# A change to a kernel

A Trainium2 kernel in raw Bass. Each change is traced through the code before it is run; then its result is given, and at the end why.

## The inputs

From the reference program:

~~~python
D_MODEL = 1024
BATCH = 1
SEQ = 256
DEPTH = 2
D_NSA = 512
D_LRU = 512
D_CONV = 512
D_MIX = D_NSA + D_LRU + D_CONV
HEAD_DIM = 64
N_HEADS = D_NSA // HEAD_DIM
N_KV = 2
N_REP = N_HEADS // N_KV
KV_W = N_KV * HEAD_DIM
L_CMP = 32
S_CMP = 16
CMP_HIDDEN = 256
L_SLC = 64
K_SEL = 16
WINDOW = 512
Q_BLOCK = 128
N_BRANCH = 3
ROPE_THETA = 10000.0
LRU_BLOCKS = 8
LRU_BLOCK_W = D_LRU // LRU_BLOCKS
LRU_CONV = 4
LRU_C = 8.0
CONV_K = 31
EPS = 1e-6
NEG = -1e30
FORCE = 1e4
COL_SIZES = (D_NSA, KV_W, KV_W, KV_W, KV_W, KV_W, KV_W, N_HEADS * N_BRANCH,
             D_NSA, D_LRU, D_LRU, D_CONV, D_CONV, D_CONV)
N_IN = D_NSA * 2 + KV_W * 6 + N_HEADS * N_BRANCH + D_LRU * 2 + D_CONV * 3
DEPTH_2 = 1
GRID_W = 64
CTX_LEN = 256
N_MOD = 6
MLA_HEADS = 4
MLA_Q_RANK = 256
MLA_KV_RANK = 128
MLA_NOPE = 128
MLA_ROPE = 64
MLA_V = 128
MLA_QK = MLA_NOPE + MLA_ROPE
ROPE_AXIS = MLA_ROPE // 2
ROPE_BASE = 10000.0
ML_HEADS = 4
ML_QK = 64
ML_V = 128
ML_CHUNK = 64
CONV_W = 3
PEER_HEADS = 8
def setup_inputs(seed=0):
    out = dict(first_inputs(seed))
    for name, value in second_inputs(seed + 1).items():
        if name != "x":
            out[name + "_2"] = value
    return out
def setup_inputs(seed=0):
    import zlib
    import numpy as np
    out = dict(_drawn_inputs(seed))
    spreads = {}
    factors = {'norm_g': 3.872,
     'b_gate': 8.0,
     'cmp_pos': 8.0,
     'lru_b_a': 8.0,
     'lru_b_i': 8.0,
     'conv_dw_b': 3.957,
     'conv_ln_g': 6.725,
     'conv_ln_b': 7.409,
     'final_g': 2.676,
     'b_ada_2': 5.685,
     'g_norm1_2': 8.0,
     'g_cq_2': 8.0,
     'g_ckv_2': 8.0,
     'g_qn_2': 8.0,
     'g_kn_2': 8.0,
     'b_igate_2': 64.0,
     'g_mlstm_2': 64.0,
     'g_norm2_2': 29.051}
    for name, (base, spread) in spreads.items():
        noise = np.random.default_rng([zlib.crc32(name.encode()), seed]).standard_normal(out[name].shape)
        drawn = base * np.exp(spread * noise) if base else spread * noise
        out[name] = __import__('jax').numpy.asarray(drawn.astype(out[name].dtype))
    for name, factor in factors.items():
        out[name] = (out[name] * factor).astype(out[name].dtype)
    return out
~~~

## The kernel

This version passes the check below. Parts that the changes do not touch are left out, as marked.

~~~python
from contextlib import ExitStack
import numpy as np
import concourse.bass as bass
from concourse import mybir
F32 = mybir.dt.float32
I32 = mybir.dt.int32
U32 = mybir.dt.uint32
ALU = mybir.AluOpType
ACT = mybir.ActivationFunctionType
AX = mybir.AxisListType
MUL, ADD, SUB, MAX, MIN = ALU.mult, ALU.add, ALU.subtract, ALU.max, ALU.min
P = 128
T = 256
NT = T // P
D = 1024
KT = D // P
# ... lines 17 to 32 left out
ML_H, ML_QK, ML_V = 4, 64, 128
# ... lines 34 to 39 left out
SIDE = 32
PEER_H, N_KEYS, TOPK = 8, 128, 16
SLOTS = PEER_H * TOPK
# ... lines 43 to 45 left out
def constants():
# ... lines 47 to 56 left out
    parts["cmp_one"] = ok.astype(float).reshape(P, -1)
    parts["blocks"] = (np.arange(P)[:, None] // CMP_PAD == np.arange(HEADS)[None]).astype(float)
    inv = (np.float32(10000.0) ** (-np.arange(0, HD, 2, dtype=np.float32) / np.float32(HD)))
    parts["inv_freq"] = np.broadcast_to(inv, (P, HD // 2))
    half = ROPE2 // 4
# ... lines 62 to 65 left out
    parts["fold"] = (np.arange(P)[:, None] % SIDE == np.arange(P)[None] % SIDE).astype(float)
    parts["iota"] = np.broadcast_to(np.arange(TOPK), (P, TOPK))
    at, where = 0, {}
# ... lines 69 to 72 left out
SIGNALS = {
    "x_normed_by_dve": ("rms_inverse", "xn_ready", "block_inverse", "block_normed", "scale1_ready", "m_inverse",
                        "x_mixed", "h2_normed", "x_scaled", "x_final", "h2_filled_by_dve"),
# ... lines 76 to 95 left out
class Events:
# ... lines 97 to 104 left out
    def tell(self, ins, name, *key, by=1):
        sem = self.sem(name)
        ins.then_inc(sem, by)
        if name.endswith("_emptied"):
            return sem, self.table[(name, *key)]
        count = SEMAPHORE.get(name, name)
        self.value[count] += by
        assert not key or (name, *key) not in self.table, (name, key)
        self.table[(name, *key)] = self.value[count]
        return sem, self.value[count]
    def at(self, name, *key):
        return self.sem(name), self.counted[(name, *key)] if self.counted else 1
# ... lines 117 to 119 left out
        self.newest, self.met = None, {}
    def wait_ge(self, sem, value):
        if self.met.get(sem.name, 0) < value:
            self.engine.wait_ge(sem, value)
            self.met[sem.name] = value
# ... lines 125 to 127 left out
    def mark(self, ins, tell=None):
# ... lines 129 to 135 left out
    def turn(self, out, a, ident, tell=None):
# ... lines 137 to 139 left out
class Vector(Runs):
    def tt(self, out, a, b, op, tell=None, settled=True):
        if settled:
            self.settle()
        return self.mark(self.engine.tensor_tensor(out, a, b, op), tell)
    def ts(self, out, a, s1, op0, s2=None, op1=None, tell=None, settled=True):
        if settled:
            self.settle()
        if s2 is None:
            return self.mark(self.engine.tensor_scalar(out, a, s1, None, op0), tell)
        return self.mark(self.engine.tensor_scalar(out, a, s1, s2, op0, op1), tell)
    def stt(self, out, a, s, b, op0, op1, tell=None, settled=True):
        if settled:
            self.settle()
        return self.mark(self.engine.scalar_tensor_tensor(out, a, s, b, op0, op1), tell)
    def copy(self, out, a, tell=None, settled=True):
        if settled:
            self.settle()
        return self.mark(self.engine.tensor_copy(out, a), tell)
    def inverse(self, out, a, tell=None):
        self.settle()
        return self.mark(self.engine.reciprocal(out, a), tell)
    def total(self, out, a, op, tell=None):
        self.settle()
        return self.mark(self.engine.tensor_reduce(out, a, AX.X, op), tell)
    def fill(self, out, value, tell=None):
        return self.mark(self.engine.memset(out, value), tell)
    def scan(self, out, a, b, init, op0, op1, tell=None, settled=True):
        if settled:
            self.settle()
        return self.mark(self.engine.tensor_tensor_scan(out, a, b, init, op0, op1), tell)
    def with_total(self, out, a, b, scale, init, op0, op1, total, tell=None):
        self.settle()
        return self.mark(self.engine.tensor_tensor_reduce(out, a, b, scale, init, op0, op1, total), tell)
class Scalar(Runs):
    def f(self, out, a, func, tell=None, settled=True, **kw):
        if settled:
            self.settle()
        return self.mark(self.engine.activation(out, a, func, **kw), tell)
    def copy(self, out, a, tell=None):
# ... lines 180 to 182 left out
    def tt(self, out, a, b, op, tell=None):
        self.settle()
        return self.mark(self.engine.tensor_tensor(out, a, b, op), tell)
    def copy(self, out, a, tell=None):
# ... lines 187 to 191 left out
class Banks:
    def __init__(self, events, pe, tiles):
        self.events, self.pe, self.tiles = events, pe, tiles
        self.turns, self.newest = [0] * len(tiles), -1
# ... lines 196 to 198 left out
    def take(self, *key):
# ... lines 200 to 204 left out
        self.events.table[("bank of", *key)] = bank
        self.events.table[(f"bank{bank}_emptied", *key)] = self.turns[bank]
        return self.tiles[bank]
    def leave(self, bank):
        self.pe.wait_ge(self.events.sem(f"bank{bank}_emptied"), self.turns[bank])
    def where(self, key):
        return self.events.table[("bank of", *key)]
    def tile(self, *key):
        return self.tiles[self.where(key)]
    def filled(self, *key):
        return (f"bank{self.where(key)}_filled", *key)
    def emptied(self, *key):
        return (f"bank{self.where(key)}_emptied", *key)
class Core:
    def __init__(self, nc, counted):
        self.nc = nc
        ev = self.events = Events(nc, counted)
        self.at = ev.at
# ... lines 223 to 226 left out
        self.sp = Sync(ev, nc.sync, "sp_done")
        tiles = [nc.alloc_psum_tensor(f"bank{i}", [P, 512], F32)[:] for i in range(8)]
        self.banks = Banks(ev, self.pe, tiles)
        self.held = tiles[4:]
    def full(self, *key):
        return self.at(*self.banks.filled(*key))
    def taken(self, *key):
        return self.at(*self.banks.emptied(*key))
# ... lines 235 to 246 left out
def first_memory(nc, stack, cond):
# ... lines 248 to 250 left out
    for name, shape in (
            ("hT", [P, KT, T]), ("xn", [P, NT, D]), ("fa", [P, FT, T]), ("fb", [P, FT, T]), ("fc", [P, FT, T]),
# ... lines 253 to 278 left out
LAYER_WEIGHTS = (
# ... lines 280 to 284 left out
    ("out2", (1, 0), ("out12", 1, 1), 4, D), ("adaA", (3, 1), ("ada", 0), KT, 512), ("out1", (2, 3), ("out12", 1, 1), 4, D),
    ("adaB", (3, 1), ("ada", 1), KT, 512), ("out0", (0, 2), ("out0", 1, 1), 4, D), ("adaC", (3, 1), ("ada", 2), KT, 512),
# ... lines 287 to 291 left out
def weight(m, l, name):
# ... lines 293 to 295 left out
    return view, (f"weights{buffer}_in", l, name)
# ... lines 297 to 315 left out
    for half in range(2):
# ... lines 317 to 321 left out
def kept_busy(c, K, bank, *widths):
    for width in widths:
        c.pe.mm(bank[:, 0:width], K["ident"], K["wide"][:, 0:width])
# ... lines 325 to 346 left out
    act.f(root, inverse, ACT.Sqrt, tell=("block_root", name, tt))
def block_normed(c, block, x, name, tt):
# ... lines 349 to 351 left out
    mean_inverse(dve, inverse, total, D, ("block_inverse", name, tt))
# ... lines 353 to 357 left out
        src, to = (block["ctx"], block["ctx"]) if name == "ctx" else (x, block["xn"])
# ... lines 359 to 361 left out
    for half in range(2):
# ... lines 363 to 373 left out
def block_filled(c, block, name, tt):
    dve, cond = c.dve, c.cond
    to, a = (block["hT_ctx"], 1) if name == "ctx" else (block["hT"], 0)
    for half in range(2):
        dve.wait_ge(*c.full("blockT", name, tt, half))
        for k in range(4):
            kt = 4 * half + k
            dve.ts(to[:, kt, tt * P:tt * P + P], c.banks.tile("blockT", name, tt, half)[:, k * P:k * P + P],
                   cond["scale1"][:, a, kt:kt + 1], MUL, cond["mod"][:, kt, a:a + 1], ADD, settled=False,
# ... lines 383 to 390 left out
def block_loads(c, block, A):
    c.sp.wait_ge(*c.taken("pw", DEPTH - 1, 2))
    c.sp.load(block["ctx"], A["ctx_2"].rearrange("b (t p) d -> p (b t) d", p=P), "ctx_in", 0)
    c.sp.load(block["fin_g"], A["final_g"].rearrange("(o n) -> o n", o=1).to_broadcast([P, D]), "fin_g_in", 0)
def first_tensor(c, m, block, K, l):
    pe, at, take, filled = c.pe, c.at, c.banks.take, c.banks.filled
    ident, hT, mixT, cond = K["ident"], m["hT"], m["mixT"], m["cond"]
    qT, kT, vr, S, PT, O = m["qT"], m["kT"], m["vr"], m["S"], m["PT"], c.held
    def by_feature(name, ch):
        view, landed = weight(m, l, name)
# ... lines 401 to 406 left out
    def by_token(name, tt, n=WIDE, l=l):
        view, landed = weight(m, l, name)
# ... lines 409 to 471 left out
    def compress(b):
        view, landed = weight(m, l, f"cmp{b}")
# ... lines 474 to 483 left out
        for half in range(2):
# ... lines 485 to 497 left out
        for half in range(2):
# ... lines 499 to 502 left out
        banks = [take("scores", l, u + g) for g in range(KV)]
# ... lines 504 to 509 left out
        banks = [take("c_scores", l, u, g) for g in range(KV)]
# ... lines 511 to 557 left out
    def pointwise(ch):
        view, landed = weight(m, l, "pw2")
        bank = take("pw", l, ch)
        if ch == 0:
            kept_busy(c, K, bank, 256)
# ... lines 563 to 568 left out
    def mix_out(key, parts, tt, n):
        bank = take(key, l, tt, n)
        for i in parts:
            view, landed = weight(m, l, f"out{i}")
            pe.wait_ge(*at(*landed))
            for k in range(4):
                pe.mm(bank[:, :], mixT[:, 4 * i + k, tt * P:tt * P + P], view[:, k, n * 512:n * 512 + 512],
                      start=(i, k) == (parts[0], 0), stop=(i, k) == (parts[-1], 3),
                      tell=filled(key, l, tt, n) if (i, k) == (parts[-1], 3) else None)
    def modulation(j):
        view, landed = weight(m, l, "ada" + "ABCD"[j])
# ... lines 580 to 586 left out
    def modulation_turned(j):
        bank = take("mod", l, j)
        kept_busy(c, K, bank, *((256, 256) if j == 3 else (256,)))
# ... lines 590 to 631 left out
    for step in range(STEPS):
        if step in (4, 16):
            kept_busy(c, K, O[0], 512 if step == 4 else 256)
# ... lines 635 to 640 left out
        if step == 3:
            kept_busy(c, K, O[0], 512, 256)
        if step == 4:
            kept_busy(c, K, O[0], 512, 512, 512)
# ... lines 645 to 659 left out
        if step == X_TURNED_AT:
            kept_busy(c, K, O[0], 512)
# ... lines 662 to 679 left out
def load_weights(c, m, A, l, name):
    sp = c.sp
# ... lines 682 to 689 left out
    view, landed = weight(m, l, name)
    sp.load(view.rearrange("p k n -> p (k n)"), src, *landed)
def load_condition(c, m, A):
    sp, rows = c.sp, m["cond"]["rows"]
# ... lines 694 to 698 left out
def load_rows(c, m, A, l):
    sp, rows, one = c.sp, m["rows"], slice(l, l + 1)
# ... lines 701 to 711 left out
def load_small(c, m, A, l):
    sp, at, one = c.sp, c.at, slice(l, l + 1)
# ... lines 714 to 730 left out
    sp, at = c.sp, c.at
# ... lines 732 to 776 left out
    dve.inverse(out, out, tell=tell)
def first_vector_start(c, m, K):
    dve, at = c.dve, c.at
# ... lines 780 to 782 left out
def positions_vector(c, m, K):
    dve, at = c.dve, c.at
# ... lines 785 to 789 left out
    part2 = float(np.float32(np.round((two_pi - part1) * 2**21) / 2**21))
# ... lines 791 to 793 left out
    for tt in range(NT):
# ... lines 795 to 803 left out
def x_normed(c, m, x, l, tt):
    dve, small = c.dve, m["small"]
    dve.wait_ge(*c.at("x_squares", l, tt))
    mean_inverse(dve, small[:, 2 + tt:3 + tt], small[:, tt:tt + 1], D, ("rms_inverse", l, tt))
    dve.wait_ge(*c.at("rms_ready", l, tt))
    dve.ts(m["xn"][:, tt, :], x[:, tt, :], small[:, 4 + tt:5 + tt], MUL, tell=("xn_ready", l, tt))
def h_filled(c, m, l, tt):
    dve = c.dve
    for half in range(2):
        dve.wait_ge(*c.full("xT", l, tt, half))
        for k in range(4):
            kt = 4 * half + k
            dve.ts(m["hT"][:, kt, tt * P:tt * P + P], c.banks.tile("xT", l, tt, half)[:, k * P:k * P + P],
                   m["gT"][:, kt:kt + 1], MUL, tell=c.banks.emptied("xT", l, tt, half) if k == 3 else None,
                   settled=False)
# ... lines 819 to 822 left out
def first_vector(c, m, block, K, x, l):
    dve, at, emptied = c.dve, c.at, c.banks.emptied
# ... lines 825 to 828 left out
    def taps(out, src, row_w, row_b, first, end, tell=None):
        dve.settle()
        step = {}
        for j in range(first, end):
            for ch in range(FT):
# ... lines 834 to 836 left out
                if j == 0:
                    step[ch] = dve.ts(out[:, ch, :], src[:, ch, 0:T], vec[:, ch, row_w:row_w + 1], MUL,
                                      vec[:, ch, row_b:row_b + 1], ADD, tell=to, settled=False)
                else:
                    step[ch] = dve.stt(out[:, ch, :], src[:, ch, j:j + T], vec[:, ch, row_w + j:row_w + j + 1],
                                       out[:, ch, :], MUL, ADD, tell=to, settled=False)
    def conv_taps(first, end):
        taps(conv, ubuf, ROW_DW, ROW_DWB, first, end, tell=("conv_done", l) if end == DW_TAPS else None)
    def taps_after(*key):
        if key in TAPS_AFTER:
            conv_taps(*TAPS_AFTER[key])
    cos, sin, r1, r2, qr, kr, vr = (m[n] for n in ("cos", "sin", "r1", "r2", "qr", "kr", "vr"))
    def rotate(tt, out, src, g, i, bank_tell=None, tell=None):
# ... lines 850 to 860 left out
        dve.tt(v2, a, s4, MUL, tell=bank_tell)
# ... lines 862 to 864 left out
    def queries(tt, l=l):
# ... lines 866 to 868 left out
    def compressed_rotated(tt, l=l):
# ... lines 870 to 913 left out
        dve.ts(sT, sT, 0.5, MUL, tell=("sT_ready", 0))
# ... lines 915 to 920 left out
    for tt in range(NT):
# ... lines 922 to 943 left out
    taps(xc, lbuf, ROW_LC, ROW_LCB, 0, LRU_TAPS, tell=("xc_ready", l))
# ... lines 945 to 955 left out
    def compressed_scores(u, qt):
        of = slice(qt * CMP_PAD, qt * CMP_PAD + CMP_PAD)
# ... lines 958 to 964 left out
        dve.tt(pc, pc, wide(mc.unsqueeze(2), [P, HEADS, CMP_PAD]), SUB, tell=("c_shifted", l, u))
# ... lines 966 to 1014 left out
    def lru_scan():
        dve.settle()
        for ch in range(FT):
            dve.scan(fc[:, ch, :], fa[:, ch, :], fd[:, ch, :], 0.0, MUL, ADD,
                     tell=("lru_scanned", l) if ch == FT - 1 else None, settled=ch == 0)
# ... lines 1020 to 1032 left out
        dve.tt(conv, conv, wide(mean.unsqueeze(1), [P, FT, T]), SUB, tell=("conv_centred", l))
# ... lines 1034 to 1036 left out
        dve.inverse(inv, inv, tell=("conv_inverse", l))
    def layer_norm_end():
# ... lines 1039 to 1041 left out
        for ch in range(FT):
            dve.ts(conv[:, ch, :], conv[:, ch, :], vec[:, ch, ROW_LNG:ROW_LNG + 1], MUL,
                   vec[:, ch, ROW_LNB:ROW_LNB + 1], ADD, tell=("conv_normed", l) if ch == FT - 1 else None, settled=False)
    def conv_act():
        dve.wait_ge(*at("conv_tanh", l))
        dve.stt(act, act, 1.0, conv, ADD, MUL, tell=("conv_act_ready", l))
# ... lines 1048 to 1051 left out
    def add_out(key, tt, n):
        dve.wait_ge(*full(key, l, tt, n))
        part = x[:, tt, n * 512:n * 512 + 512]
        dve.tt(part, tile(key, l, tt, n)[:, :], part, ADD, tell=emptied(key, l, tt, n), settled=False)
# ... lines 1056 to 1103 left out
    for step in range(STEPS):
# ... lines 1105 to 1121 left out
        if l + 1 == DEPTH:
            for work in BLOCK_NORMS.get(step, ()):
                block_normed(c, block, x, *work)
# ... lines 1125 to 1137 left out
def first_scalar(c, m, block, x, l):
    act, at, emptied = c.act, c.at, c.banks.emptied
# ... lines 1140 to 1143 left out
    half, neg = (m["sc"][:, i * 2 * FT:(i + 1) * 2 * FT].rearrange("p (c l) -> p c l", l=DEPTH)[:, :, l] for i in range(2))
    def squares(l, tt):
        if l:
            act.wait_ge(*c.taken("out0", l - 1, tt, 1))
        else:
            act.wait_ge(*at(f"x{tt}_in", 0))
# ... lines 1150 to 1212 left out
        act.f(fd, fd, ACT.Sqrt, tell=("lru_root", l))
# ... lines 1214 to 1254 left out
    for step in range(STEPS):
# ... lines 1256 to 1272 left out
        if l + 1 == DEPTH:
            for work in BLOCK_NORMS.get(step, ()):
                block_squares(c, block, x, *work)
# ... lines 1276 to 1278 left out
MIX_WEIGHTS = {
# ... lines 1280 to 1282 left out
    "out0": ("wo", 0, 4, D), "out1": ("w0", 0, 4, D), "out1 again": ("wo", 0, 4, D)}
# ... lines 1284 to 1287 left out
SOURCES = [[(0, 1, 2), (0, 1, 2, 3)], [(0, 1, 2, 3), (0, 1, 3)]]
ROWS2 = SIDE + ML_H
def mix_weight(m, name):
    buffer, col, k, n = MIX_WEIGHTS[name]
    view = m[buffer][:, col:col + k * n].rearrange("p (k n) -> p k n", k=k)
    return view, ("mix_ukv_in" if name == "ukv" else f"mix_{buffer}_in", name)
def second_memory(nc, stack):
    def tile(name, shape, dt=F32):
        return stack.enter_context(nc.sbuf_tensor("e_" + name, shape, dt))[:]
    m = {}
    for name, shape, dt in (
            ("h2q", [P, 2, D], F32), ("hT", [P, 2 * KT * T], F32), ("gt2", [P, D], F32), ("w_pq", [P, KT, 2 * P], F32),
# ... lines 1300 to 1308 stand in the diff
def mix_memory(nc, stack, second, cond):
    def tile(name, shape, dt=F32):
        return stack.enter_context(nc.sbuf_tensor("m_" + name, shape, dt))[:]
    m = dict(cond, gt2=second["gt2"])
    first, later = {}, {}
    for name, shape in (("ctx", [P, NT, D]), ("xn", [P, NT, D]), ("w0", [P, 4096]), ("w1", [P, 4096])):
        m[name] = tile(name, shape)
    for name, shape in (("W", [P, 2, 2, TILES, P]), ("mixT", [P, KT, P]), ("o_gate", [P, ML_H * ML_V]),
                        ("qnT", [P, MLA_H, P])):
        first[name] = tile(name + "0", shape)
    for name, shape in (
            ("knT", [P, MLA_H, 2 * T]), ("krT", [P, 2, 2 * T]), ("qrT", [P, 2, T]), ("qnT", [P, MLA_H, P]),
# ... lines 1321 to 1325 left out
    for name, shape in (
            ("wo", [P, 4096]), ("gt1", [P, D]), ("v_ext", [P, TILES, ML_H, ML_V + 1]), ("qk_lat", [P, 4, T + 2]),
# ... lines 1328 to 1334 left out
    m["fin_g"], m["sq"] = second["h2q"][:, 0], second["h2q"][:, 1]
# ... lines 1336 to 1358 left out
    first["xn"], first["sq"] = first["W"].rearrange("p b d s t -> p (b d s t)")[:, 0:D], m["sq"]
# ... lines 1360 to 1362 left out
    later["xn"], later["sq"] = later["W"].rearrange("p b d s t -> p (b d s t)")[:, 0:D], lat[:, 0:D]
# ... lines 1364 to 1368 left out
def mix_tensor(c, m, K):
    pe, at, take, filled = c.pe, c.at, c.banks.take, c.banks.filled
# ... lines 1371 to 1392 left out
    def conv_input(o):
# ... lines 1394 to 1396 left out
        col = (o if o < 4 else o - 2) * P
        for k in range(KT):
            pe.mm(bank[:, 0:T], view[:, k, col:col + P], hTs[o < 4][:, k, :],
# ... lines 1400 to 1430 left out
        for half in range(2):
# ... lines 1432 to 1438 left out
        for half in range(2):
# ... lines 1440 to 1474 left out
    for n in range(last - 1):
        heads_turned(n)
        product(n + 2)
        for work in HEAD_FILL.get(n, ()):
            fill(*work)
# ... lines 1480 to 1484 left out
    kept_busy(c, K, tile.values, 256)
# ... lines 1486 to 1488 left out
    for h in range(MLA_H):
# ... lines 1490 to 1498 left out
        for work in TILE_FILL.get(h, ()):
            fill(*work)
# ... lines 1501 to 1504 left out
        for work in TILE_LATE.get(h, ()):
            fill(*work)
# ... lines 1507 to 1527 left out
class TileOnTensor:
    def __init__(self, c, m, K, tt):
        self.c, self.m, self.K, self.tt, self.s = c, m, K, tt, m["tile"][tt]
        self.values, self.out = c.banks.tiles[(4, 6)[tt]], c.banks.tiles[6:8]
    def att_scores(self, *heads):
        c, m, tt = self.c, self.m, self.tt
        banks = [c.banks.take("att_scores", tt, h) for h in heads]
        for bank, h in zip(banks, heads):
            c.pe.mm(bank[:, :], self.s["qnT"][:, h, :], m["knT"][:, h, :], start=True, stop=False)
        for bank, h in zip(banks, heads):
            side = slice((h % 2) * ROPE2, (h % 2) * ROPE2 + ROPE2)
# ... lines 1539 to 1541 left out
        c, tt, p_sb = self.c, self.tt, self.s["p_sb"]
# ... lines 1543 to 1548 left out
        c, tt, PT = self.c, self.tt, self.s["PT"]
# ... lines 1550 to 1556 left out
        c, tt = self.c, self.tt
# ... lines 1558 to 1563 left out
        c, tt = self.c, self.tt
# ... lines 1565 to 1569 left out
    def lstm_scores(self, h):
        c, m, tt = self.c, self.m, self.tt
        half = slice((h % 2) * ML_QK, (h % 2) * ML_QK + ML_QK)
# ... lines 1573 to 1577 left out
        c, tt, W = self.c, self.tt, self.s["W"]
# ... lines 1579 to 1587 left out
        c, tt = self.c, self.tt
# ... lines 1589 to 1594 left out
        c, m, tt = self.c, self.m, self.tt
# ... lines 1596 to 1609 left out
        c, tt = self.c, self.tt
        for half in range(2):
# ... lines 1612 to 1617 left out
    sp = c.sp
# ... lines 1619 to 1621 left out
def mix_sync(c, m, K, A):
    sp, at = c.sp, c.at
# ... lines 1624 to 1628 left out
    sp.load(m["gt1"], A["b_ada_2"][:, 2 * D:3 * D].to_broadcast([P, D]), "m_small_in", "gt1")
    sp.load(m["gt2"], A["b_ada_2"][:, 5 * D:6 * D].to_broadcast([P, D]), "m_small_in", "gt2")
# ... lines 1631 to 1639 left out
def mix_vector(c, m, K, x):
    dve, at, emptied = c.dve, c.at, c.banks.emptied
# ... lines 1642 to 1649 left out
    def ranks(o):
# ... lines 1651 to 1653 left out
        dve.copy(ckv[:, o, :], tile("mla", o)[:, Q_RANK:B_QK], settled=False)
        dve.tt(gates[:, o, :], tile("mla", o)[:, B_QK:B_QK + 16], m["b_if"], ADD, tell=emptied("mla", o), settled=False)
# ... lines 1656 to 1658 left out
        to = raw[:, ch % 2, :]
# ... lines 1660 to 1664 left out
        to = T if ch < 4 else 0
# ... lines 1666 to 1687 left out
    def gate_rows(a):
        dve.wait_ge(*full("gate", a))
        dst = m["gt1"] if a < 6 else m["gt2"]
        cols = slice(a % 2 * 512, a % 2 * 512 + 512)
        dve.tt(dst[:, cols], tile("gate", a)[:, :], dst[:, cols], ADD, tell=emptied("gate", a))
# ... lines 1693 to 1714 left out
    for d in range(2):
        of = slice(d * SIDE, d * SIDE + ML_H)
# ... lines 1717 to 1738 left out
    def sums(d):
        side = slice(d * SIDE, d * SIDE + ML_H)
# ... lines 1741 to 1754 left out
    dve.tt(E, F, M, ADD, tell=("E_sum", 0))
# ... lines 1756 to 1782 left out
        dve.tt(b, b, r1, ADD, tell=("heads_normed", n))
# ... lines 1784 to 1788 left out
    def columns():
        dve.wait_ge(*full("lstm_cols"))
        bank = tile("lstm_cols")[:, 0:(TILES + NT) * ROWS2].rearrange("p (i r) -> p i r", r=ROWS2)
        for d in range(2):
            cols = bank[:, :, d * SIDE:d * SIDE + ML_H]
            dve.copy(m["gcol"][:, d], cols[:, 0:TILES, :])
            dve.copy(m["ecol"][:, :, :, d], cols[:, TILES:, :], tell=emptied("lstm_cols") if d else None)
# ... lines 1796 to 1838 left out
class TileOnVector:
    def __init__(self, c, m, K, x, tt):
        self.c, self.m, self.K, self.x, self.tt, self.s = c, m, K, x, tt, m["tile"][tt]
        self.values, self.out = c.banks.tiles[(4, 6)[tt]], c.banks.tiles[6:8]
    def att_max(self, h):
        c, tt = self.c, self.tt
# ... lines 1845 to 1851 left out
        c, tt = self.c, self.tt
# ... lines 1853 to 1859 left out
        c, tt, to = self.c, self.tt, self.s["masked"]
# ... lines 1861 to 1865 left out
    def scored(self, h):
        c, tt, W = self.c, self.tt, self.s["W"]
# ... lines 1868 to 1873 left out
        for d, a, z in runs:
            c.dve.tt(W[:, d, a:z, :], W[:, d, a:z, :], bank[:, a:z, :], MUL, settled=(d, a) == (0, 0),
                     tell=c.banks.emptied("lstm_scores", tt, h) if (d, a, z) == runs[-1] else None)
    def lstm_summed(self, half):
        c, m, tt, dve = self.c, self.m, self.tt, self.c.dve
        hs = slice(2 * half, 2 * half + 2)
# ... lines 1880 to 1888 left out
        dve.tt(b, num[:, :, 1, 0:ML_V], wide(d[:, :, 1:2], shape), MUL, settled=False)
# ... lines 1890 to 1893 left out
    def lstm_gated(self, half):
        c, m, tt, dve = self.c, self.m, self.tt, self.c.dve
        hs = slice(2 * half, 2 * half + 2)
# ... lines 1897 to 1900 left out
    def mixed(self):
        c, tt, xn = self.c, self.tt, self.s["xn"]
        for h in range(2):
            cols = slice(h * 512, h * 512 + 512)
            c.dve.wait_ge(*c.at("mix_done", tt, 1, h))
            c.dve.tt(xn[:, cols], self.out[h][:, :], self.m["gt1"][:, cols], MUL)
            c.dve.tt(self.x[:, tt, cols], self.x[:, tt, cols], xn[:, cols], ADD, tell=("x_mixed", tt, h))
    def mean_inverse(self):
        c, tt, small = self.c, self.tt, self.m["small"]
        mean = small[:, 58 + tt:59 + tt]
        c.dve.wait_ge(*c.at("m_squares", "h2", tt, 0))
        c.dve.ts(mean, small[:, 56 + tt:57 + tt], 1.0 / D, MUL, EPS, ADD)
        c.dve.wait_ge(*c.at("m_squares", "h2", tt, 1))
        c.dve.stt(mean, small[:, 62 + tt:63 + tt], 1.0 / D, mean, MUL, ADD)
        c.dve.inverse(mean, mean, tell=("m_inverse", "h2", tt))
    def filled(self, to, half):
        c, m, tt = self.c, self.m, self.tt
        c.dve.wait_ge(*c.full("h2T", tt, half))
        for k in range(4):
            kt = 4 * half + k
            c.dve.ts(to[:, kt, tt * P:tt * P + P], c.banks.tile("h2T", tt, half)[:, k * P:k * P + P], m["scale2"][:, kt:kt + 1], MUL,
                     m["mod"][:, 24 + kt, 0:1], ADD,
                     tell=c.banks.emptied("h2T", tt, half) if k == 3 else ("h2_filled_by_dve", tt, kt), settled=False)
    def normed(self):
        c, tt = self.c, self.tt
        c.dve.wait_ge(*c.at("m_root", "h2", tt))
        c.dve.ts(self.s["xn"], self.x[:, tt, :], self.m["small"][:, 60 + tt:61 + tt], MUL, tell=("h2_normed", tt))
def mix_scalar(c, m, K, x):
    act, at, emptied = c.act, c.at, c.banks.emptied
# ... lines 1930 to 1941 left out
        act.f(inv, root, ACT.Sqrt, tell=("m_root", name))
# ... lines 1943 to 1954 left out
    def product(n):
# ... lines 1956 to 1959 left out
        for half in range(2):
            to = slice(2 * half, 2 * half + 2)
# ... lines 1962 to 1981 left out
        act.f(inv, root, ACT.Sqrt, tell=("head_root", n))
# ... lines 1983 to 2039 left out
class TileOnScalar:
    def __init__(self, c, m, K, x, tt):
        self.c, self.m, self.K, self.x, self.tt, self.s = c, m, K, x, tt, m["tile"][tt]
    def att_exp(self, h):
        c, m, tt, p_sb = self.c, self.m, self.tt, self.s["p_sb"]
# ... lines 2045 to 2051 left out
        c, tt, PT = self.c, self.tt, self.s["PT"]
# ... lines 2053 to 2057 left out
        c, tt = self.c, self.tt
# ... lines 2059 to 2061 left out
    def decays(self, h):
        c, m, tt, W = self.c, self.m, self.tt, self.s["W"]
# ... lines 2064 to 2068 left out
        work = sorted(((d, src) for d in range(2) for src in SOURCES[tt][d]), key=lambda w: w[1] != NT + tt)
        for d, src in work:
# ... lines 2071 to 2073 left out
            else:
                c.act.f(to, c.banks.tile("levels", tt, h)[:, d * P:d * P + P], ACT.Exp, bias=bias, scale=-1.0,
                        tell=c.banks.emptied("levels", tt, h) if (d, src) == work[-1] else None)
    def outputs(self, h):
        c, tt = self.c, self.tt
# ... lines 2079 to 2082 left out
        c, tt, small = self.c, self.tt, self.m["small"]
# ... lines 2084 to 2086 left out
        c, tt = self.c, self.tt
# ... lines 2088 to 2092 left out
    def squares(self):
        c, tt = self.c, self.tt
        for h, total in enumerate((56 + tt, 62 + tt)):
            cols = slice(h * 512, h * 512 + 512)
            c.act.wait_ge(*c.at("x_mixed", tt, h))
            c.act.f(self.s["sq"][:, cols], self.x[:, tt, cols], ACT.Square, accum_out=self.m["small"][:, total:total + 1],
                    settled=h == 0, tell=("m_squares", "h2", tt, h))
    def root(self):
        c, tt, small = self.c, self.tt, self.m["small"]
        c.act.wait_ge(*c.at("m_inverse", "h2", tt))
        c.act.f(small[:, 60 + tt:61 + tt], small[:, 58 + tt:59 + tt], ACT.Sqrt, tell=("m_root", "h2", tt))
    def filled(self, to, half):
        c, m, tt = self.c, self.m, self.tt
        c.act.wait_ge(*c.full("h2T", tt, half))
        for k in range(4):
            kt = 4 * half + k
            c.act.f(to[:, kt, tt * P:tt * P + P], c.banks.tile("h2T", tt, half)[:, k * P:k * P + P], ACT.Identity,
                    scale=m["scale2"][:, kt:kt + 1], bias=m["mod"][:, 24 + kt, 0:1], settled=k == 0,
                    tell=c.banks.emptied("h2T", tt, half) if k == 3 else ("h2_filled_by_act", tt, kt))
BUFS, BATCH = TOPK, 4
QUARTERS = P // SIDE
LEAD = 5
TURNS = [(h, 0) for h in range(LEAD)] + [(LEAD - 1, 1)] + [(h, t) for h in range(LEAD, PEER_H) for t in range(NT)]
TURNS += [(h, 1) for h in range(LEAD - 1)]
PER_TURN = BUFS // BATCH
BATCHES = len(TURNS) * PER_TURN
ROOM_AT = {2: 8, 3: 17}
def places_of_batches():
    place, before, latest = [], [], {0: None, 1: None}
    for g in range(BATCHES):
        latest.update({p: None for p, first in ROOM_AT.items() if first == g})
        p = min(latest, key=lambda p: (-1 if latest[p] is None else latest[p], p))
# ... lines 2125 to 2128 left out
PLACE, BEFORE = places_of_batches()
LAST_OF = {tile: max(k for k, t in enumerate(TURNS) if t[1] == tile) for tile in range(NT)}
FIRST_OF = {tile: min(k for k, t in enumerate(TURNS) if t[1] == tile) for tile in range(NT)}
def parts_of_batch(g):
    size = 2 if g < ROOM_AT[3] else BATCH
    return [(c, c + size) for c in range(0, BATCH, size)]
def last_part(g):
    return g, parts_of_batch(g)[-1][0]
ROUTING_STEPS = ("queries", "copied", "scores", "scored", "halves", "candidates", "places", "list", "weights", "weighted")
# ... lines 2138 to 2141 left out
def routing_at(half):
    return [(step, k) for k, halves in ROUTING_AT.items() for step, at_half in zip(ROUTING_STEPS, halves) if at_half == half]
def second_tile_at(g):
    work = [("values", g - 1)] if 1 <= g <= MLA_H else []
    work += [("attention", g)] if g < MLA_H else []
    work += [("outputs", g - 4)] if 4 <= g < 4 + ML_H else []
    work += [("levels", g - 3)] if 3 <= g < 3 + ML_H else []
    return work + {5: [("att_out",)], 6: [("att_turn",)], 7: [("out0", 0)], 8: [("out0", 1), ("summed", 0)],
# ... lines 2150 to 2152 left out
def peer_memory(nc, stack, second, cond):
# ... lines 2154 to 2156 left out
    m["uv"] = [tile(f"uv{j}", [P, 2 * D]) for j in range(BUFS)]
    more = tile("h2q1", [P, QUARTERS, D])
    left = second["hT"][:, KT * T:].rearrange("p (c d) -> p c d", c=2)
    m["h2q"] = [[left[:, 0], left[:, 1], second["h2q"][:, 0], second["h2q"][:, 1]], [more[:, c] for c in range(QUARTERS)]]
    m["hT"] = second["hT"][:, 0:KT * T].rearrange("p (k t) -> p k t", k=KT)
    m["scores"] = cond["mod_rows"][:, 0:2 * N_KEYS].rearrange("p (a k) -> p a k", a=2)
    m["fold_w"] = cond["mod_rows"][:, 2 * N_KEYS:].rearrange("p (b n s) -> p b n s", b=2, n=BATCH)
    return m
def peer_tensor(c, m, mix, K):
    pe, at, take, filled = c.pe, c.at, c.banks.take, c.banks.filled
    bank_k, bank_q = c.banks.tiles[0:2]
    acc = [c.banks.tiles[4:6], c.banks.tiles[6:8]]
    hT, ident = m["hT"], K["ident"]
    h2_rows = [m["h2q"][tt][QUARTERS - 1] for tt in range(NT)]
# ... lines 2171 to 2175 left out
        tt = TURNS[k][1]
# ... lines 2177 to 2191 left out
    def scores(k):
        held = keys_held(k)
        pe.wait_ge(*at(f"{held}_in", key_turn(k)))
# ... lines 2195 to 2197 left out
    def spread(bank, src, tell):
# ... lines 2199 to 2204 left out
    def list_spread(k):
        pe.wait_ge(*at("chosen_set", k))
        leave_keys()
        spread(bank_k[:, 2 * P + BUFS:2 * P + 2 * BUFS], m["e01"][:, 0], ("list_spread", k))
        in_keys[:] = [("list_set", k)]
    def weights_spread(k):
        pe.wait_ge(*at("routed", k))
        leave_keys()
        spread(bank_k[:, 2 * P:2 * P + BUFS], m["best"][:, k % 2], ("weight_spread", k))
        in_keys[:] = [("weight_set", k)]
    def tokens_turned(tt):
        for half in range(2):
# ... lines 2217 to 2220 left out
    def quarter_spread(tt, q):
        tokens = slice(q * SIDE, q * SIDE + SIDE)
        for half in range(2):
            bank = take("h2q", tt, q, half)
            if q == 0:
                pe.wait_ge(*c.taken("h2_rows", tt, half))
            pe.mm(bank[:, :], K["spread"][tokens, :], h2_rows[tt][tokens, half * 512:half * 512 + 512],
                  tell=filled("h2q", tt, q, half))
    def add(g, c0, c1):
        k, batch = divmod(g, PER_TURN)
        tt = TURNS[k][1]
        first, last = (k, batch) == (FIRST_OF[tt], 0), (k, batch) == (LAST_OF[tt], PER_TURN - 1)
        if first:
            for bank in ((4, 5), (6, 7))[tt]:
# ... lines 2235 to 2246 stand in the diff
            pe.mm(acc[tt][h][n * SIDE:n * SIDE + SIDE, :], m["diag"][:, j, :], m["uv"][j][:, D + h * 512:D + h * 512 + 512],
                  start=first, stop=last, skip_group_check=True, tile_position=(0, n * SIDE), tell=tell)
    def route(steps, *names):
        for step, k in steps:
            if step not in names:
                continue
            if step == "queries":
                queries(k)
            elif step == "scores":
                scores(k)
            elif step == "list":
# ... lines 2258 to 2292 left out
    kept_busy(c, K, bank_q, 256)
# ... lines 2294 to 2297 left out
    kept_busy(c, K, bank_k, 512)
    quarter_spread(0, 0)
    kept_busy(c, K, bank_k, 512)
# ... lines 2301 to 2304 left out
    scores(1)
    c.banks.rotate(7)
    later.att_scores(0)
    output_gate(mix, c, range(KT // 2, KT))
    c.banks.rotate(2, 3, 7)
    quarter_spread(0, 2)
    quarter_spread(0, 3)
    for g in range(BATCHES):
        route(routing_at(2 * g), "list")
        for step in second_tile_at(g):
            mixers(*step)
        one, *others = parts_of_batch(g)
# ... lines 2317 to 2322 stand in the diff
        route(routing_at(2 * g), "scores", "weights", "queries")
        for more in others:
            add(g, *more)
        route(routing_at(2 * g + 1), "scores", "weights", "queries")
def key_turn(k):
    return k - 1 if k and TURNS[k][0] == TURNS[k - 1][0] else k
LOADED = [k for k in range(len(TURNS)) if key_turn(k) == k]
def keys_held(k):
    return ("keys", "keysT")[LOADED.index(key_turn(k)) % 2]
def load_head(c, m, A, k):
    sp, at = c.sp, c.at
    head, n = TURNS[k][0], LOADED.index(k)
    if n >= 2:
        sp.wait_ge(*at("scores_done", LOADED[n - 1] - 1))
    sp.load(m[keys_held(k)].rearrange("p a n -> p (a n)"), A["keys"][head], f"{keys_held(k)}_in", k)
    if k:
        sp.wait_ge(*at("queries_done", k - 1))
    sp.load(m["w_pq"].rearrange("p k n -> p (k n)"), A["w_pq"][head], "w_pq_in", k)
def peer_sync(c, m, mix, A, x, out):
    sp, at = c.sp, c.at
    sp.wait_ge(*c.full("rope", len(HEAD_WORK) - 1))
    for k in range(len(TURNS)):
        if k == 5:
            sp.wait_ge(*at("mix_done", 1, 0, 1))
            mix_load(c, mix, A, "out1 again")
        if key_turn(k) == k:
            load_head(c, m, A, k)
# ... lines 2350 to 2356 stand in the diff
    dve, at = c.dve, c.at
    h2q, bank_k = m["h2q"], c.banks.tiles[0]
    acc = [c.banks.tiles[4:6], c.banks.tiles[6:8]]
    sv, si, sif, cand, hot, best, pos, part, partf, e01, gap, norm, rest = (
        m[n] for n in ("sv", "si", "sif", "cand", "hot", "best", "pos", "part", "partf", "e01", "gap", "norm", "rest"))
    def top16(values, scratch, out_v, out_i):
        dve.settle()
        dve.mark(c.nc.vector.max(out_v[:, 0:8], values))
        dve.settle()
        dve.mark(c.nc.vector.max_index(out_i[:, 0:8], out_v[:, 0:8], values))
        dve.settle()
        dve.mark(c.nc.vector.match_replace(scratch, out_v[:, 0:8], values, -3e38))
# ... lines 2369 to 2372 left out
    shape = [P, TOPK, TOPK]
    def halves(k):
        dve.wait_ge(*at("scores_set", k))
        for a in range(2):
            top16(m["scores"][:, a, :], rest[:, 0:N_KEYS], sv[:, a, :], si[:, a, :])
        dve.settle()
        dve.copy(sif, si, tell=("halves_done", k))
    def candidates(k):
# ... lines 2381 to 2383 left out
        dve.tt(cand.rearrange("p (i j) -> p i j", i=TOPK), wide(sv[:, 0, :].unsqueeze(2), shape),
               wide(sv[:, 1, :].unsqueeze(1), shape), ADD)
        top16(cand, rest, top, pos)
        dve.tt(gap, top, wide(top[:, 0:1], [P, TOPK]), SUB, tell=("gap_set", k))
    def places(k):
        top, total = best[:, k % 2], norm[:, k % 2:k % 2 + 1]
        both = [P, 2, TOPK, TOPK]
        dve.ts(part[:, 0], pos, 4, ALU.logical_shift_right)
        dve.ts(part[:, 1], pos, 15, ALU.bitwise_and, settled=False)
        dve.copy(partf, part)
        dve.tt(hot, wide(partf.unsqueeze(3), both), wide(K["iota"].unsqueeze(1).unsqueeze(1), both), ALU.is_equal)
        dve.tt(hot, hot, wide(sif.unsqueeze(2), both), MUL)
        dve.total(e01, hot, ADD)
        dve.stt(e01[:, 0], e01[:, 0], float(N_KEYS), e01[:, 1], MUL, ADD, tell=("chosen_set", k))
        dve.wait_ge(*at("exp_set", k))
        dve.inverse(total, total)
        dve.ts(top, top, total, MUL, tell=("routed", k))
    def listed(k):
# ... lines 2402 to 2409 stand in the diff
            if step not in names:
                continue
            if step == "halves":
                halves(k)
            elif step == "candidates":
                candidates(k)
            elif step == "places":
                places(k)
            elif step == "list":
                listed(k)
    def dots(g, c0, c1):
        tt = TURNS[g // PER_TURN][1]
        for n in range(c0, c1):
            j = PLACE[g] * BATCH + n
            dve.wait_ge(*at(f"uv_in{j}", g))
            if n == c0 and BEFORE[g] is not None:
                dve.wait_ge(*at("gelu_set", *last_part(BEFORE[g])))
            if g // PER_TURN == FIRST_OF[tt]:
                dve.wait_ge(*c.taken("h2q", tt, n, 1))
            u = m["uv"][j][:, 0:D]
            dve.mark(c.nc.vector.tensor_tensor_reduce(u, u, h2q[tt][n], 1.0, 0.0, MUL, ADD, m["dot"][:, j:j + 1]),
                     ("dots_set", g, c0) if n == c1 - 1 else None)
    def finish(tt):
        g = LAST_OF[tt] * PER_TURN + PER_TURN - 1
        for h in range(2):
# ... lines 2435 to 2442 stand in the diff
            later.att_max(*a)
        elif step == "att_out":
            later.attention_out()
        elif step == "summed":
            later.lstm_summed(*a)
        elif step == "gated":
            later.lstm_gated(*a)
        elif step == "normed":
            later.mean_inverse()
    def mixers_after(step, *a):
        if step == "levels":
# ... lines 2454 to 2463 left out
    halves(0)
    candidates(0)
    places(0)
    listed(0)
    halves(1)
    later.att_max(0)
    for g in range(BATCHES):
# ... lines 2471 to 2475 left out
        if not others:
            route(routing_at(2 * g), "halves", "candidates", "places")
        for step in second_tile_at(g):
            mixers_after(*step)
        if others:
            route(routing_at(2 * g), "halves", "candidates", "places")
# ... lines 2482 to 2485 left out
        route(routing_at(2 * g + 1), "halves", "candidates", "places")
# ... lines 2487 to 2489 left out
def peer_scalar(c, m, mix, K, x):
    act, at = c.act, c.at
    bank_k, bank_q = c.banks.tiles[0:2]
# ... lines 2493 to 2502 left out
    def soft(k):
        act.wait_ge(*at("gap_set", k))
        act.f(m["best"][:, k % 2], m["gap"], ACT.Exp, accum_out=m["norm"][:, k % 2:k % 2 + 1], tell=("exp_set", k))
    def weighted(k):
        act.wait_ge(*at("weight_spread", k))
        act.copy(m["weight"][:, k % 2], bank_k[:, 2 * P:2 * P + BUFS], tell=("weight_set", k))
    def gelu(g, c0, c1):
        cols = slice(PLACE[g] * BATCH + c0, PLACE[g] * BATCH + c1)
        act.wait_ge(*at("dots_set", g, c0))
        act.f(m["act"][:, cols], m["dot"][:, cols], ACT.Gelu, tell=("gelu_set", g, c0))
        if BEFORE[g] is not None:
            for half in range(c0 // 2, (c1 + 1) // 2):
                act.wait_ge(*at(f"uv_free{PLACE[g]}{half}", BEFORE[g]))
        for n in range(c0, c1):
            j = PLACE[g] * BATCH + n
            act.f(m["diag"][:, j, :], m["fold_w"][:, g % 2, n, :], ACT.Copy, scale=m["act"][:, j:j + 1], settled=n == c0,
                  tell=("diags_set", g, c0) if n == c1 - 1 else None)
    def folded(g):
        k, batch = divmod(g, PER_TURN)
        for n in range(BATCH):
            slot = batch * BATCH + n
            act.f(m["fold_w"][:, g % 2, n, :], K["fold"], ACT.Copy, scale=m["weight"][:, k % 2, slot:slot + 1], settled=n == 0)
    def tokens_set(tt):
        for half in range(2):
            act.wait_ge(*c.full("h2_rows", tt, half))
            act.copy(m["h2q"][tt][QUARTERS - 1][:, half * 512:half * 512 + 512], c.banks.tile("h2_rows", tt, half),
                     tell=c.banks.emptied("h2_rows", tt, half))
    def quarter_set(tt, q):
        for half in range(2):
            act.wait_ge(*c.full("h2q", tt, q, half))
            act.copy(m["h2q"][tt][q][:, half * 512:half * 512 + 512], c.banks.tile("h2q", tt, q, half),
                     tell=c.banks.emptied("h2q", tt, q, half))
# ... lines 2535 to 2592 left out
    for g in range(BATCHES):
# ... lines 2594 to 2596 left out
        for step in sorted(second_tile_at(g), key=lambda step: step[0] != "levels"):
            mixers(*step)
        route(routing_at(2 * g), "scored", "candidates", "weighted")
        if second_tile_at(g) or any(step == "candidates" for step, _ in routing_at(2 * g)):
            act.f(m["spare"], m["spare"], ACT.Gelu)
        for more in others:
            gelu(g, *more)
        for step in second_tile_at(g):
            mixers_late(*step)
        route(routing_at(2 * g + 1), "copied", "scored", "candidates", "weighted")
        if g + 1 < BATCHES:
            folded(g + 1)
# ... lines 2609 to 2614 stand in the diff
    for g in range(BATCHES):
        if g % PER_TURN == 0:
            pool.wait_ge(*at("list_set", g // PER_TURN))
        for n in range(BATCH):
            if BEFORE[g] is None and PLACE[g] == 1 and n == 0:
                pool.wait_ge(*c.full("o", 1))
            if BEFORE[g] is None and PLACE[g] == 2 and n == 0:
                pool.wait_ge(*at("att_values", 1, MLA_H - 1))
            if BEFORE[g] is None and PLACE[g] == 2 and n == BATCH - 1:
                pool.wait_ge(*c.full("lstm_scores", 1, ML_H - 1))
            if BEFORE[g] is None and PLACE[g] == 3 and n == 0:
                pool.wait_ge(*c.taken("h2T", 1, 1))
            if BEFORE[g] is not None:
                pool.wait_ge(*at(f"uv_free{PLACE[g]}{n // 2}", BEFORE[g]))
            j, slot = PLACE[g] * BATCH + n, g % PER_TURN * BATCH + n
            if g < BATCHES - 1:
# ... lines 2631 to 2642 stand in the diff
def parts_of(nc, keep, A, out, counted):
    c = Core(nc, counted)
    _, where = constants()
    x = nc.alloc_sbuf_tensor("x_sb", [P, NT, D], F32)[:]
    table = nc.alloc_sbuf_tensor("constants", [P, max(b for _, b in where.values())], F32)[:]
    K = {name: table[:, a:b] for name, (a, b) in where.items()}
    zeros = where["zeros"][0]
    K["spread"], K["fold"] = K["fold"], K["fold"][:, 0:SIDE]
    K["ones"] = K["cmp_one"][:, CMP_PAD:CMP_PAD + 1]
    K["masks"] = table[:, zeros + P:zeros + 3 * P].rearrange("p (d t) -> p d t", d=2)
    K["wide"] = table[:, 0:4 * P]
# ... lines 2654 to 2700 left out
def declared(nc, arrays):
    A = {}
    for name, a in arrays.items():
        A[name] = nc.dram_tensor(f"in_{name}_dram", a.shape, mybir.dt.from_np(a.dtype), kind="ExternalInput").ap()
    return A, nc.dram_tensor("out_0_dram", (T, D), F32, kind="ExternalOutput").ap()
# ... lines 2706 to 2729 left out
def kernel(**inputs):
# ... lines 2731 to 2735 left out
    laid = [("constants", constants()[0]), ("experts", rows), *weights_laid(inputs), ("w_pq", w_pq), ("keys", keys)]
# ... lines 2737 to 2742 left out
    return r.results[0]["out_0_dram"].reshape(1, T, D)
~~~

## The check

Each version is built for the chip and then run in the instruction-level simulator with its race detector on. The run must end, and the outputs must be finite and agree with the reference within bounds. A version can fail by a data race, a semaphore race, a deadlock, NaN or inf, wrong values, a read of memory that it has not written, or a refusal by the build. The simulator fills memory that was never written with NaN and refuses most reads of bytes that still belong to an earlier tile.

## Change 1, to the kernel above

~~~diff
--- before.py
+++ after.py
@@ -1300,9 +1300,9 @@
             ("keys", [P, 2, P], F32), ("keysT", [P, 2, P], F32), ("qT", [P, 2, P], F32), ("cand", [P, TOPK * TOPK], F32),
             ("hot", [P, 2 * TOPK * TOPK], F32), ("diag", [P, BUFS, SIDE], F32),
             ("dot", [P, BUFS], F32), ("act", [P, BUFS], F32), ("spare", [P, 1], F32),
-            ("listed", [P, 2, BUFS], U32), ("listed_uv", [P, 2, BATCH], U32), ("weight", [P, 2, BUFS], F32), ("sv", [P, 2, TOPK], F32), ("si", [P, 2, TOPK], U32),
+            ("listed", [P, 2, BUFS], U32), ("listed_uv", [P, 3, BATCH], U32), ("weight", [P, 2, BUFS], F32), ("sv", [P, 2, TOPK], F32), ("si", [P, 2, TOPK], U32),
             ("sif", [P, 2, TOPK], F32), ("best", [P, 2, TOPK], F32), ("pos", [P, TOPK], U32), ("part", [P, 2, TOPK], U32),
-            ("partf", [P, 2, TOPK], F32), ("e01", [P, 2, TOPK], F32), ("gap", [P, TOPK], F32), ("norm", [P, 8], F32)):
+            ("partf", [P, 2, TOPK], F32), ("e01", [P, 2, TOPK], F32), ("gap", [P, TOPK], F32), ("norm", [P, 2], F32)):
         m[name] = tile(name, shape, dt)
     m["rest"], m["hot"] = m["hot"][:, 0:TOPK * TOPK], m["hot"].rearrange("p (a i j) -> p a i j", a=2, i=TOPK)
     return m
@@ -2235,12 +2235,10 @@
                 c.banks.leave(bank)
         pe.wait_ge(*at("diags_set", g, c0))
         work = [(h, n) for h in range(2) for n in range(c0, c1)]
-        if g == BATCHES - 1:
-            work.sort(key=lambda w: w[1])
         for h, n in work:
             j = PLACE[g] * BATCH + n
             if g == BATCHES - 1:
-                pe.wait_ge(*at(f"v_in{j}", g))
+                pe.wait_ge(*at(f"v{h}_in{j}", g))
             tell = (f"uv_free{PLACE[g]}{n // 2}", g) if h and n % 2 else None
             if last and (h, n) == (0, BATCH - 1):
                 tell = ("sum_done", tt)
@@ -2317,6 +2315,8 @@
         if g == BATCHES - 2:
             c.banks.leave(2)
             kept_busy(c, K, c.banks.tiles[2], *[512] * 5)
+        if g == BATCHES - 1:
+            kept_busy(c, K, c.banks.tiles[2], *[512] * 3)
         add(g, *one)
         for step in second_tile_at(g):
             mixers_after(*step)
@@ -2350,7 +2350,7 @@
     for tt in range(NT):
         for h in range(2):
             cols = slice(h * 512, h * 512 + 512)
-            sp.wait_ge(*at("x_final_by_pool" if (tt, h) == (NT - 1, 0) else "x_final", tt, h))
+            sp.wait_ge(*at("x_final", tt, h))
             sp.load(out[tt * P:tt * P + P, cols], x[:, tt, cols], "stored", tt, h)
     sp.wait_ge(*at("stored", NT - 1, 1))
 def peer_vector(c, m, mix, K, x):
@@ -2402,8 +2402,9 @@
         dve.wait_ge(*at("list_spread", k))
         spread = bank_k[:, 2 * P + BUFS:2 * P + 2 * BUFS]
         if k == len(TURNS) - 1:
-            for half in range(2):
-                dve.ts(m["listed_uv"][:, half], spread[:, BUFS - BATCH:BUFS], 2.0, MUL, float(half), ADD)
+            dve.ts(m["listed_uv"][:, 0], spread[:, BUFS - BATCH:BUFS], 2.0, MUL)
+            for h in range(2):
+                dve.ts(m["listed_uv"][:, 1 + h], spread[:, BUFS - BATCH:BUFS], 4.0, MUL, 2.0 + h, ADD, settled=False)
         dve.copy(m["listed"][:, k % 2], spread, tell=("list_set", k))
     def route(steps, *names):
         for step, k in steps:
@@ -2435,8 +2436,7 @@
             cols = slice(h * 512, h * 512 + 512)
             dve.wait_ge(*(at(f"uv_free{PLACE[g]}1", g) if h else at("sum_done", tt)))
             dve.tt(h2q[tt][0][:, cols], acc[tt][h], m["gt2"][:, cols], MUL, tell=("x_scaled", tt, h))
-            if (tt, h) != (NT - 1, 0):
-                dve.tt(x[:, tt, cols], x[:, tt, cols], h2q[tt][0][:, cols], ADD, tell=("x_final", tt, h))
+            dve.tt(x[:, tt, cols], x[:, tt, cols], h2q[tt][0][:, cols], ADD, tell=("x_final", tt, h))
     first, later = TileOnVector(c, mix, K, x, 0), TileOnVector(c, mix, K, x, 1)
     def mixers(step, *a):
         if step == "attention" and a[0]:
@@ -2609,6 +2609,7 @@
 def peer_gpsimd(c, m, A, x):
     pool, at = c.pool, c.at
     halves = A["experts"].rearrange("n (a d) -> (n a) d", a=2)
+    quarters = A["experts"].rearrange("n (a d) -> (n a) d", a=4)
     def fetch(to, rows, of, *tell):
         ins = c.nc.gpsimd.indirect_dma_start(out=to, out_offset=None, in_=rows, in_offset=bass.IndirectOffsetOnAxis(ap=of, axis=0))
         c.events.tell(ins, *tell, by=16)
@@ -2631,12 +2632,10 @@
                 fetch(m["uv"][j], A["experts"], m["listed"][:, g // PER_TURN % 2, slot:slot + 1], f"uv_in{j}", g)
             else:
                 fetch(m["uv"][j][:, 0:D], halves, m["listed_uv"][:, 0, n:n + 1], f"uv_in{j}", g)
-    for n in range(BATCH):
-        j = PLACE[BATCHES - 1] * BATCH + n
-        fetch(m["uv"][j][:, D:2 * D], halves, m["listed_uv"][:, 1, n:n + 1], f"v_in{j}", BATCHES - 1)
-    cols = slice(0, 512)
-    pool.wait_ge(*at("x_scaled", NT - 1, 0))
-    pool.tt(x[:, NT - 1, cols], x[:, NT - 1, cols], m["h2q"][NT - 1][0][:, cols], ADD, tell=("x_final_by_pool", NT - 1, 0))
+    for h in range(2):
+        for n in range(BATCH):
+            j, col = PLACE[BATCHES - 1] * BATCH + n, D + h * 512
+            fetch(m["uv"][j][:, col:col + 512], quarters, m["listed_uv"][:, 1 + h, n:n + 1], f"v{h}_in{j}", BATCHES - 1)
 def program(nc, A, out, counted):
     with ExitStack() as keep:
         return parts_of(nc, keep, A, out, counted)
~~~

### Trace

1. Hunks in order.
 - Memory: `listed_uv` goes from [P,2,4] to [P,3,4] U32, and `norm` from [P,8] to [P,2] F32.
 - PE `add`: the sort for the last batch goes, and the wait becomes `v{h}_in{j}`.
 - PE loop: three 512-wide `kept_busy` matmuls into bank 2 at g = BATCHES-1.
 - SP: the store of (1,0) waits on `x_final`.
 - DVE `listed`: three `ts` instead of two, with multipliers 2 and 4.
 - DVE `finish`: the final add is unconditional.
 - Pool: a `quarters` view is added, eight 512-column fetches replace four 1024-column ones, and Pool's add of x is removed.

2. Sizes. `listed_uv` grows from 32 to 48 bytes per partition and `norm` shrinks from 32 to 8, so the raw sum falls by 8 bytes. If the allocator rounds to 32 bytes, the change is +32 instead. The total cannot be formed from the printed lines, and the growth is tiny. Does anything index `norm` past column 1? The printed users are `norm[:, k % 2:k % 2 + 1]` in `places` and `m["norm"][:, k % 2:k % 2 + 1]` in `soft`. Both stay in columns 0 and 1. Lines left out could name it, but no printed line does.

3. Index values. An expert row has 2D = 2048 elements, u in 0..1023 and v in 1024..2047; the ordinary fetch puts u at `[:, 0:D]` and v at `[:, D:]`. `quarters` has rows of 512, so row 4e+q starts at element 512q of expert e. The v halves are q = 2 and q = 3. The code computes `4.0, MUL, 2.0 + h, ADD`, which gives 4e+2 and 4e+3. For e = 0 these are 2 and 3; for e = 16383 (127*128+127) they are 65534 and 65535, the last rows of a 65536-row view. The Trainium skill's VectorE page says integer work runs in fp32 and is exact below 2^24, so 65535 converts exactly. `listed_uv[:, 0]` is 2e, the u row of `halves`, matching `listed_uv[:, 0, n:n + 1]`. The V slices use `1 + h`, matching the writes.

4. Operands of the new `ts`. With s2 None, the helper emits `tensor_scalar(out, a, s1, None, op0)`, a branch already used by `x_normed`. The input is PSUM bank 0, read by VectorE, and the output is [P,4] U32 in SBUF. GpSimd touches no PSUM here.

5. Are the three writes complete before Pool reads them? The first `ts` is settled. The next two have `settled=False`, read the same `spread`, and write disjoint slices 1 and 2, so they need nothing from the first. Then `dve.copy(m["listed"]..., tell=("list_set", k))` settles by default, so it waits on the newest mark, the last `ts`. VectorE is strict FIFO, so that completion covers all three. Pool waits `at("list_set", g // PER_TURN)` at g = 60 with k = 15, ahead of g = 63. That wait closes it, and `listed_uv` is written only in that turn.

6. Is the v region free before the eight fetches? TURNS has 16 entries (5+1+6+4) and PER_TURN is 4, so BATCHES = 64. At g = 63, Pool waits `uv_free{PLACE}{n // 2}` for BEFORE[63], at n = 0 and 1 for half 0, and at n = 2 and 3 for half 1, before issuing the u fetches. BEFORE is not None so late unless a place was never used, and all places open by g = 17. `uv_free` is told by PE on h = 1, n odd; the TensorE page says matmuls complete in program order, so earlier reads of v for both h are finished. The eight fetches come after the loop, with both halves met. They write `[D, D+512)` and `[D+512, 2D)`, disjoint from each other and from the u fetch and from the in-place `dots` write to `[0, D)`.

7. Semaphores of the fetches. Each of the eight uses its own name `v0_in{j}` or `v1_in{j}`, one increment of 16. The DMA page warns that two DMAs in flight on one semaphore can meet a wait early; no sharing happens here unless a left-out SEMAPHORE map groups these names, and such a map would have to name them. Eight names replace four plus `x_final_by_pool`, a net of three more. The total count cannot be formed.

8. PE order at g = 63. `parts_of_batch(63)` gives size 4, so one part (0,4). Work is (0,0),(0,1),(0,2),(0,3),(1,0)..(1,3). Waits run v0_in for four j, then v1_in for four j, the same order as Pool issues, and Pool needs nothing from g = 63 on PE, so no cycle forms. Tells: (0,3) gives `sum_done`; (1,1) gives `uv_free..0`; (1,3) gives `uv_free..1`. Every (h,n) accumulates with start false, since the first of tile 1 was long before, so reordering by h changes no has_written behaviour. Each h has its own bank, and each n its own quadrant.

9. Does an early `sum_done` let DVE collide with PE? For tt = 1, acc is tiles 6 and 7. After (0,3), all h = 0 matmuls are complete, and DVE reads bank 6. PE is then writing only bank 7. DVE reads bank 7 after `uv_free{PLACE[g]}1` at g = 63, told by (1,3), the last matmul. The sort's removal leaves nothing writing bank 6 after its tell.

10. New filler matmuls. At g = 62 `c.banks.leave(2)` waits for bank 2's last reader and five fillers write it. At g = 63 three more write it. Could something take bank 2 in between, making the fillers overwrite live data? `second_tile_at(62)` has only bounded entries near small g in the printed lines; the routing of turn 15 must have produced its list by g = 60, and its weights before `folded(60)`. `ROUTING_AT` is left out, but no further turn exists to route. PE writes follow one another on one in-order queue, over the full array with default start. No engine reads bank 2 afterwards, and the operands are constants already loaded. The fillers need no new wait.

11. The final add. `finish(1)` at h = 0: `x_scaled` is written to `h2q[1][0]`, then the add is a settled `tt`, so it sees it. Its x columns 0..511 were last written by DVE in `mixed` and read by ScalarE in `squares` and by DVE in `normed`; DVE waited `m_squares` in `mean_inverse`. Nothing on Pool touches x any more. `x_final` is told for (0,0),(0,1),(1,0),(1,1), each key once, so the assertion in `tell` holds. It shares the `x_normed_by_dve` count, incremented by DVE only and in order, and SP waits `x_final` for each (tt, h). The removed `x_final_by_pool` wait had its only printed producer and consumer removed together. `x_scaled` at (1,0) merely loses its waiter.

12. Weighing. No fault was found. The riskiest new access is PE reading `uv[j][:, D + h*512 : ...]` from the split fetch; `pe.wait_ge(*at(f"v{h}_in{j}", g))` closes it, with `listed_uv[:, 1 + h]` ordered by `list_set`. What remains open are unseen totals of space and semaphores and an unseen use of `norm`, all small. The forecast is that the version passes.

Verdict before the run: it passes the check (chance of passing: 90 in 100).

### Result

The version passed the check.

## Why change 1 passed

A near version failed with a semaphore race:

~~~text
SemaphoreRace: PE (I-7005) waits for semaphore $171 v_in0 >= 16, which can be met by Pool (I-11121) (incremented it to 16) and also by Pool (I-11133) (incremented it to 32): on hardware the wait may pass after either.
~~~

From that version to this one:

~~~diff
--- before.py
+++ after.py
@@ -1303,5 +1303,5 @@
             ("listed", [P, 2, BUFS], U32), ("listed_uv", [P, 3, BATCH], U32), ("weight", [P, 2, BUFS], F32), ("sv", [P, 2, TOPK], F32), ("si", [P, 2, TOPK], U32),
             ("sif", [P, 2, TOPK], F32), ("best", [P, 2, TOPK], F32), ("pos", [P, TOPK], U32), ("part", [P, 2, TOPK], U32),
-            ("partf", [P, 2, TOPK], F32), ("e01", [P, 2, TOPK], F32), ("gap", [P, TOPK], F32), ("norm", [P, 8], F32)):
+            ("partf", [P, 2, TOPK], F32), ("e01", [P, 2, TOPK], F32), ("gap", [P, TOPK], F32), ("norm", [P, 2], F32)):
         m[name] = tile(name, shape, dt)
     m["rest"], m["hot"] = m["hot"][:, 0:TOPK * TOPK], m["hot"].rearrange("p (a i j) -> p a i j", a=2, i=TOPK)
@@ -2239,5 +2239,5 @@
             j = PLACE[g] * BATCH + n
             if g == BATCHES - 1:
-                pe.wait_ge(*at(f"v_in{j}", g, h))
+                pe.wait_ge(*at(f"v{h}_in{j}", g))
             tell = (f"uv_free{PLACE[g]}{n // 2}", g) if h and n % 2 else None
             if last and (h, n) == (0, BATCH - 1):
@@ -2636,5 +2636,5 @@
         for n in range(BATCH):
             j, col = PLACE[BATCHES - 1] * BATCH + n, D + h * 512
-            fetch(m["uv"][j][:, col:col + 512], quarters, m["listed_uv"][:, 1 + h, n:n + 1], f"v_in{j}", BATCHES - 1, h)
+            fetch(m["uv"][j][:, col:col + 512], quarters, m["listed_uv"][:, 1 + h, n:n + 1], f"v{h}_in{j}", BATCHES - 1)
 def program(nc, A, out, counted):
     with ExitStack() as keep:
~~~

The place that could break most easily is the split V fetch. The last batch now has two fetches into each slot j, one per 512-column half, and Pool issues all eight with no wait between them. PE must not multiply half 0 of a slot before that half has landed.

In the near version both halves used `f"v_in{j}"` with key `(g, h)`, so one semaphore climbed 16, then 32. The message says PE's wait for `v_in0 >= 16` can be met by Pool I-11121 or by I-11133. The DMA page gives the reason: each fetch counts up as up to 16 SDMA engines finish independently, and a later DMA's early completions can fill an earlier one's count. A pass of that wait therefore does not show that half 0 is in SBUF.

This version names the semaphore `f"v{h}_in{j}"` on both sides, in `fetch` and in `pe.wait_ge(*at(f"v{h}_in{j}", g))`. Each semaphore gets one increment of 16 and the wait asks for all of it. The deciding rule, separate semaphores for DMAs that are in flight together and waited for separately, comes from the DMA page and the message agrees. Whether the near version gives wrong values on a chip is not run.

The trace in hindsight. The forecast was right. Step 7 decided it: it tested the eight fetches for a shared semaphore and closed on `v0_in{j}` and `v1_in{j}`, with the DMA page's early-count warning. Step 8 paired PE's waits with the same names, and step 12 named this access as the riskiest.



Steps 2, 7 and 10 rest partly on left-out lines: other users of `norm`, the `SEMAPHORE` map and semaphore total, and `ROUTING_AT` with the rest of `second_tile_at`. Step 6 takes `BEFORE[63]` as set although part of `places_of_batches` is left out. The pass settles, for the build and simulator, that space and semaphores suffice and that the fillers in bank 2 and the narrower `norm` do no harm.

To carry over. When one DMA is split into several that are in flight together, check that each partial wait has a semaphore that no in-flight DMA outside its count increments; a separate key on a shared count is not enough.
